# A change to a kernel

A Trainium2 kernel in raw Bass. Each change is traced through the code before it is run; then its result is given, and at the end why.

## The inputs

From the reference program:

~~~python
D_MODEL = 1024
BATCH = 1
SEQ = 256
DEPTH = 1
CHUNK = 64
N_ATTN_HEADS = 8
HEAD_DIM = 64
D_ATTN = N_ATTN_HEADS * HEAD_DIM
D_LRU = D_MODEL - D_ATTN
N_LRU_BLOCKS = 8
LRU_BLOCK = D_LRU // N_LRU_BLOCKS
CONV_WIDTH = 4
LRU_C = 8.0
N_IDX_HEADS = 8
IDX_DIM = 64
TOPK_MAX = 256
Q_BLOCK = 128
NUM_BUCKETS = 32
MAX_DISTANCE = 128
D_FF = 2816
N_MOD = 9
EPS = 1e-6
SPLIT_SIZES = (D_ATTN, D_ATTN, D_ATTN, N_IDX_HEADS * IDX_DIM, IDX_DIM, N_IDX_HEADS, D_LRU, D_LRU)
D_IN = sum(SPLIT_SIZES)
DEPTH_2 = 2
HGRN_WIDTH = D_MODEL // 4
HGRN_HEADS = HGRN_WIDTH // HEAD_DIM
HGRN_KEY_DIM = HEAD_DIM
HGRN_VAL_DIM = HEAD_DIM
HGRN_KEY_WIDTH = HGRN_HEADS * HGRN_KEY_DIM
HGRN_CHUNK = 64
ATTN_WIDTH = 3 * D_MODEL // 8
ATTN_HEADS = ATTN_WIDTH // HEAD_DIM
DILATED_PAIRS = ((128, 1), (512, 4), (2048, 16))
ATTN_BLOCK = 128
MAX_DISTANCE_2 = 2048
SSM_WIDTH = D_MODEL - HGRN_WIDTH - ATTN_WIDTH
SSM_HEADS = SSM_WIDTH // HEAD_DIM
SSM_GROUPS = 2
SSM_STATE = 128
SSM_CONV = 4
def setup_inputs(seed=0):
    out = dict(first_inputs(seed))
    for name, value in second_inputs(seed + 1).items():
        if name != "x":
            out[name + "_2"] = value
    return out
def setup_inputs(seed=0):
    import zlib
    import numpy as np
    out = dict(_drawn_inputs(seed))
    spreads = {}
    factors = {'lru_conv_b': 3.131,
     'lru_b_a': 8.0,
     'lru_b_i': 8.0,
     'hgrn_norm_w_2': 8.0,
     'q_norm_w_2': 8.0,
     'k_norm_w_2': 8.0,
     'rel_bias_2': 5.023,
     'ssm_conv_b_2': 3.081,
     'ssm_d_2': 8.0,
     'ssm_norm_w_2': 3.837,
     'ffn_norm_w_2': 8.0,
     'peer_w_query_2': 3.271,
     'peer_sub_keys_2': 3.271,
     'peer_down_2': 3.576,
     'peer_up_2': 3.219}
    for name, (base, spread) in spreads.items():
        noise = np.random.default_rng([zlib.crc32(name.encode()), seed]).standard_normal(out[name].shape)
        drawn = base * np.exp(spread * noise) if base else spread * noise
        out[name] = jnp.asarray(drawn.astype(out[name].dtype))
    for name, factor in factors.items():
        out[name] = (out[name] * factor).astype(out[name].dtype)
    return out
~~~

## The kernel

This version passes the check below. Parts that the changes do not touch are left out, as marked.

~~~python
from contextlib import ExitStack
import math
import numpy as np
import concourse.bass as bass
from concourse import mybir
AF = mybir.ActivationFunctionType
ALU = mybir.AluOpType
AX = mybir.AxisListType
F32 = mybir.dt.float32
F32R = mybir.dt.float32r
U32 = mybir.dt.uint32
T = 256
D = 1024
EPS = 1e-6
NFF = 22
NRAW = 4
NSPLIT = 3
COLS = 52896
# ... lines 19 to 31 left out
ADA_ORDER = [8 * j + k for k in range(8) for j in (1, 0)] + list(range(16, 72))
ADA_FIRST = 16
ADA_SLOTS = (10, 4)
PRE_G = {1: ("ffn1_pre_g", 0), 4: ("mix_pre_g", 1), 7: ("ffn2_pre_g", 2)}
ADA_BESIDE = (1, 4, 7, 10)
ADA_COUNT = {"ffn1": (36, 62), "mix1": (12, 11), "ffn2": (8, 48)}
def rr(ap):
    return ap.bitcast(F32R)
def by_rows(heads, per):
    even, odd = list(range(0, heads, 2)), list(range(1, heads, 2))
    return [(even[i:i + per], odd[i:i + per]) for i in range(0, len(even), per)]
def half(h):
    return slice(64 * (h % 2), 64 * (h % 2) + 64)
class Plan:
    def __init__(self, nc, ctx):
        self.nc, self.ctx = nc, ctx
        self.queue = {n: [] for n in ("pe", "act", "dve", "pool", "sp")}
# ... lines 49 to 55 left out
    def wait(self, lane, after):
        need = {}
        stack = [after]
        while stack:
            t = stack.pop()
            if t is None:
                continue
            if isinstance(t, list):
                stack.extend(t)
                continue
            need[t[0]] = max(need.get(t[0], 0), t[1])
        for s, v in need.items():
            if self.seen[lane].get(s, 0) < v:
                self.seen[lane][s] = v
                self.queue[lane].append((None, s, v))
    def put(self, lane, fn, args, kw, after, signal):
        self.wait(lane, after)
        if not signal:
            self.queue[lane].append((fn, args, kw, None, 0))
            return None
        self.queue[lane].append((fn, args, kw, self.sem[lane], 1))
        self.count[lane] += 1
        return (self.sem[lane], self.count[lane])
    def pe(self, fn, *args, after=None, signal=True, **kw):
        return self.put("pe", fn, args, kw, after, signal)
    def act(self, fn, *args, after=None, signal=True, **kw):
        return self.put("act", fn, args, kw, after, signal)
    def dve(self, fn, *args, after=None, **kw):
        return self.put("dve", fn, args, kw, after, True)
    def pool(self, fn, *args, after=None, **kw):
        return self.put("pool", fn, args, kw, after, True)
    def dma(self, lane, fn, slot, out, in_, after=None):
        self.wait(lane, after)
# ... lines 89 to 91 left out
    def now(self):
        return [(self.sem[n], self.count[n]) for n in ("pe", "act", "dve", "pool") if self.count[n]]
# ... lines 94 to 106 left out
class Free:
    def __init__(self, items, first=None):
        self.items = [(x, first) for x in items]
    def take(self):
        return self.items.pop(0)
    def give(self, x, *tokens):
        self.items.append((x, list(tokens)))
class Arena:
    def __init__(self, K, at=0, end=COLS):
# ... lines 116 to 124 left out
    def get3(self, k, n):
        return self.get(k * n).rearrange("p (k n) -> p k n", k=k)
class Weights:
    def __init__(self, P, tiles, raw, hi, lo):
        self.P, self.tiles, self.raw, self.hi, self.lo = P, tiles, raw, hi, lo
        self.nr, self.ns = len(raw), len(hi)
        self.slots = [Slot(P, f"w{k}") for k in range(self.nr)]
# ... lines 132 to 137 stand in the diff
            if k >= self.nr and k - self.nr not in self.raw_free:
                return
            s = k % self.nr
# ... lines 141 to 147 stand in the diff
        raw = self.raw[k % self.nr]
        if self.tiles[k][1]:
            self.ready[k] = (raw, None, self.loaded[k])
            self.n_split += 1
            return True
        p = self.n_pair
        if p >= self.ns and (p - self.ns) not in self.pair_free:
            return False
# ... lines 156 to 172 stand in the diff
            assert self.split()
        self.i += 1
        return (k,) + self.ready[k]
    def done(self, k, token, ahead=True):
        if self.tiles[k][1]:
            self.raw_free[k] = [token]
            self.load()
        else:
            self.pair_free[self.pair_of[k]] = [token]
        if ahead:
            self.ahead()
    def ahead(self, n=NSPLIT):
        while n and self.n_split - self.i < self.ns and self.split():
            n -= 1
class Kernel:
    def __init__(self, nc, ctx, dram, tiles, cols, consts, debug=None):
        self.nc, self.ctx, self.dram, self.debug = nc, ctx, dram, debug
        self.P = P = Plan(nc, ctx)
        self.cols, self.consts = cols, consts
        ctx.enter_context(nc.sbuf_tensor("arena", [128, COLS], F32))
        self.base = nc.sbuf_base - 4 * COLS
# ... lines 194 to 196 left out
        raw = [f.get(1024) for _ in range(NRAW)]
        hi = [f.get(1024) for _ in range(NSPLIT)]
        lo = [f.get(1024) for _ in range(NSPLIT)]
# ... lines 200 to 214 left out
        self.xn = self.tensor(self.xn_at, 2 * D).rearrange("p (t d) -> p t d", t=2)
        self.xn_free, self.xn_tok, self.sq = None, {}, {}
        banks = [ctx.enter_context(nc.psum_tensor(f"bank{k}", [128, 512], F32)) for k in range(8)]
        self.banks = Free([b[:, :] for b in banks])
# ... lines 219 to 223 left out
        self.x_tok = []
        for t in range(2):
            tok = P.dma("pool", self.dma_p, self.slot_in[2 + t], self.x[:, t], x[:, 0, t])
            self.x_tok.append([tok, tok])
        self.t_con = P.dma("pool", self.dma_p, self.slot_in[1], self.con, dram["consts"])
        self.t_par = P.dma("pool", self.dma_p, self.slot_in[0], self.par, dram["params"])
        self.W = Weights(P, tiles, raw, hi, lo)
        self.fence = self.ended = None
# ... lines 232 to 234 left out
        self.h_tok = self.h_free = None
        self.tasks = []
        P.wait("pe", [self.t_par, self.t_con])
# ... lines 238 to 245 left out
        o, n = self.consts[name]
        if o >= self.consts["_first"]:
            return self.con_hyb[:, o - self.consts["_first"]:o - self.consts["_first"] + n]
        return self.con[:, o:o + n]
    def tiny(self, n=1):
        assert self.n_small + n <= NSMALL, self.n_small
# ... lines 252 to 264 stand in the diff
    def normalise(self, t):
        P, nc = self.P, self.nc
        r, b = self.sq[t]
        self.xn_tok[t] = [P.dve(nc.vector.tensor_scalar, self.xn[:, t, 512 * m:512 * (m + 1)],
                                self.x[:, t, 512 * m:512 * (m + 1)], r, None, op0=ALU.mult,
                                after=[self.x_tok[t][m], b, self.xn_free]) for m in range(2)]
    def stage(self, name, end=COLS):
        P = self.P
        self.fence = self.ended or P.now()
        self.ended = None
        P.phase(name)
        self.n_stage += 1
        self.n_small = 0
        self.small = self.smalls[self.n_stage % 2]
        self.x_T = self.transposes(lambda t, k: self.xn[:, t, 128 * k:128 * (k + 1)], list(range(8)),
                                   lambda t, k: self.xn_tok[t][k // 4])
        self.W.ahead()
        self.W.lows = DVE_LOWS
        for lane in ("act", "dve", "pool"):
            P.wait(lane, self.fence)
        return Arena(self, self.work_at, end)
    def beside(self, *tasks, rate=1):
        self.tasks += [(task, rate) for task in tasks]
    def step(self):
        for task, rate in list(self.tasks):
# ... lines 290 to 293 left out
    def until(self, task):
        while any(t is task for t, _ in self.tasks):
# ... lines 296 to 301 left out
    def dump(self, name, ap, *tokens):
        if self.debug is not None and name in self.debug:
            t = self.P.dma("pool", self.dma_p, self.slot_dbg, self.debug[name], ap, list(tokens))
            self.P.wait("pool", t)
    def rstd(self, ss, n, scale, after):
        P, nc = self.P, self.nc
        v, r = self.tiny(n), self.tiny(n)
        a = P.dve(nc.vector.tensor_scalar, v, ss, scale, EPS, op0=ALU.mult, op1=ALU.add, after=after)
        half = self.const("minus_half").to_broadcast([128, n])
        return r, P.pool(nc.gpsimd.tensor_tensor, r, v, half, ALU.pow, after=a)
    def rstd_row(self, ss, after):
        P, nc = self.P, self.nc
        v, r = self.tiny(), self.tiny()
        a = P.dve(nc.vector.scalar_tensor_tensor, v, ss[:, 0:1], EPS, ss[:, 1:2], ALU.add, ALU.add, after=after)
        return r, P.pool(nc.gpsimd.tensor_tensor, r, v, self.const("minus_half"), ALU.pow, after=a)
    def mm3(self, out, a_hi, a_lo, b_hi, b_lo, start, stop, after=None, signal=False):
        P, mm = self.P, self.nc.tensor.matmul
        P.pe(mm, out, a_hi, b_hi, start=start, stop=False, after=after, signal=False)
        P.pe(mm, out, a_hi, b_lo, start=False, stop=False, signal=False)
        return P.pe(mm, out, a_lo, b_hi, start=False, stop=stop, signal=stop or signal)
    def transposes(self, src, chunks, tok):
        P, nc = self.P, self.nc
        n = -(-len(chunks) // 2)
        banks = [self.banks.take() for _ in range(n)]
        last = {}
# ... lines 327 to 333 left out
        self.xn_free = [last[i] for i in last]
        return [b for b, _ in banks], last
    def features(self, turned, chunks, column, work=None, dest=None, after=None):
        hhi, hlo = dest or (self.hhi, self.hlo)
        h_free = after if dest else self.h_free
        at = (lambda a, k: a[k]) if dest else (lambda a, k: a[:, k])
        P, nc = self.P, self.nc
        banks, last = turned
        n = len(banks)
        out, before, read = {}, {}, {i: [] for i in range(n)}
        full, rest = None, []
        def low():
            k, f, h = rest.pop(0)
            out[k] = P.dve(nc.vector.tensor_tensor, rr(at(hlo, k)), f, at(hhi, k), ALU.subtract, after=h)
            full.give(f, out[k])
        for i, k in enumerate(chunks):
            b = i % n
            ps = banks[b][:, 256 * (i // n):256 * (i // n) + 256]
            s, c, tok = column(k)
            if c is None:
                kw = {} if s is None else {"scale": s}
                h = P.act(nc.scalar.activation, rr(at(hhi, k)), ps, AF.Copy,
                          after=[last[b], before.get(b), h_free], **kw)
                if s is None:
                    out[k] = P.dve(nc.vector.tensor_tensor, rr(at(hlo, k)), ps, at(hhi, k), ALU.subtract, after=h)
                else:
                    out[k] = P.dve(nc.vector.scalar_tensor_tensor, rr(at(hlo, k)), ps, s, at(hhi, k), ALU.mult,
                                   ALU.subtract, after=h)
                before[b] = out[k]
                read[b] = [out[k]]
            else:
                full = full or Free([work.get(T) for _ in range(4)])
                f, free = full.take()
# ... lines 367 to 373 stand in the diff
            low()
        for b in range(n):
            self.banks.give(banks[b], read[b])
        return out
    def linear_T(self, out, free=None):
        k, hi, lo, tok = self.W.next()
        for c in range(8):
            last = self.mm3(out, hi[:, 128 * c:128 * (c + 1)], lo[:, 128 * c:128 * (c + 1)],
                            rr(self.hhi[:, c]), rr(self.hlo[:, c]), c == 0, c == 7, [tok, self.h_tok[c], free])
        if self.step_first:
            self.step()
        self.W.done(k, last)
# ... lines 386 to 389 left out
        bank, free = self.banks.take()
# ... lines 391 to 393 left out
    def linear_N(self, cols=512):
        taken = [self.banks.take() for _ in range(2)]
        n = 1024 // cols
        for q in range(8 // n):
            k, hi, lo, tok = self.W.next()
            for i in range(n):
                c = n * q + i
                w = slice(cols * i, cols * (i + 1))
                last = [self.mm3(taken[t][0][:, 0:cols], rr(self.hhi[:, c, 128 * t:128 * (t + 1)]),
                                 rr(self.hlo[:, c, 128 * t:128 * (t + 1)]), hi[:, w], lo[:, w], c == 0, c == 7,
                                 [tok, self.h_tok[c], taken[t][1]], signal=(i == n - 1)) for t in range(2)]
            self.W.done(k, last[1])
            self.step()
        return [b for b, _ in taken], last
    def contract(self, parts, banks, first, n=8, lead=3):
        P = self.P
        def product(t, m, j, part, w, signal):
            hi, lo, tok = part
            _, whi, wlo, wtok = w
            q, c = slice(128 * t, 128 * (t + 1)), slice(512 * m, 512 * (m + 1))
            return self.mm3(banks[t][m], hi[:, q], lo[:, q], whi[:, c], wlo[:, c], j == 0, j == n - 1,
                            [tok, wtok, first], signal)
        parts = iter(parts)
        for j in range(n - lead):
            part, w = next(parts), self.W.next()
            for t in range(2):
                for m in range(2):
                    self.read_tok = product(t, m, j, part, w, t == 1 and m == 1)
            self.W.done(w[0], self.read_tok)
            self.step()
        for task, _ in self.tasks:
            self.finish(task)
        tail = [(next(parts), self.W.next()) for _ in range(lead)]
        self.W.lows = POOL_LOWS
        for t in range(2):
            last = []
            for m in range(2):
                for i, (part, w) in enumerate(tail):
                    tok = product(t, m, n - lead + i, part, w, t == 1 and m == 1)
                    if t == 1 and m == 1:
                        self.W.done(w[0], tok, False)
                last.append(tok)
            yield t, last
# ... lines 437 to 439 left out
    def ada_start(self):
        P, nc = self.P, self.nc
        self.sc = self.tensor(COLS - 1024, 1024)
        self.ada_buf = [self.tensor(COLS - 1024 * (k + 2), 1024) for k in range(ADA_SLOTS[0])]
        self.ada_slots = [Slot(P, f"ada{k}") for k in range(ADA_SLOTS[0])]
# ... lines 445 to 450 left out
        for _ in range(ADA_SLOTS[0]):
            self.ada_load("sp")
    def ada_slot(self, n):
        return n % ADA_SLOTS[0] if n < ADA_FIRST else (n - ADA_FIRST) % ADA_SLOTS[1]
# ... lines 455 to 462 left out
    def ada_tile(self):
        P, V = self.P, self.nc.vector
# ... lines 465 to 467 left out
        if n in ADA_BESIDE:
            a = P.pool(self.nc.gpsimd.tensor_tensor, w, w, self.sc, ALU.mult, after=[self.ada_loaded[n], self.sc_tok])
            used = P.act(self.nc.scalar.activation, w, w, AF.Copy, accum_out=self.mod[:, o:o + 1], after=a)
        else:
            used = P.dve(V.tensor_tensor_reduce, w, w, self.sc, 1.0, 0.0, ALU.mult, ALU.add,
# ... lines 473 to 482 left out
    def add_b_ada(self, j, k, n):
        o = 8 * j + k
        m = self.mod[:, o:o + n]
        return self.P.dve(self.nc.vector.tensor_tensor, m, m, self.col("b_ada", o, n), ALU.add,
                          after=[self.ada_cols[o + i] for i in range(n)])
    def add_scale(self, j, k, n):
        name, i = PRE_G[j]
        self.mod_tok[j] = self.P.dve(self.nc.vector.scalar_tensor_tensor, self.scales[:, i, k:k + n],
                                     self.mod[:, 8 * j + k:8 * j + k + n], 1.0, self.col(name, k, n), ALU.add, ALU.mult,
                                     after=self.mod_tok[j])
    def modulation(self, j):
        scale = self.scales[:, PRE_G[j + 1][1]]
        return lambda k: (scale[:, k:k + 1], self.mod[:, 8 * j + k:8 * j + k + 1], [self.mod_tok[j], self.mod_tok[j + 1]])
    def ada_rest(self, stage):
        n, steps = ADA_COUNT[stage]
# ... lines 498 to 501 left out
    def small_vectors(self):
        P, nc = self.P, self.nc
        V = nc.vector
# ... lines 505 to 507 left out
        lam, l1, l2, l3 = self.col("lru_lambda", 0, 4), self.tiny(4), self.tiny(4), self.tiny(4)
        a = P.act(nc.scalar.activation, l1, lam, AF.Abs)
        a = P.act(nc.scalar.activation, l2, l1, AF.Exp, scale=-1.0, after=a)
        a = P.act(nc.scalar.activation, l3, l2, AF.Ln, bias=1.0, after=a)
        l4 = self.tiny(4)
        b = P.dve(V.tensor_scalar, l4, lam, -1.0, 0.0, op0=ALU.mult, op1=ALU.max)
        yield 1
        b = P.dve(V.tensor_tensor, l4, l4, l3, ALU.add, after=[a, b])
        self.sp4_tok = P.dve(V.tensor_scalar, self.sp4, l4, 4.0, None, op0=ALU.mult, after=b)
        x0, x1 = self.col("hgrn_lower", 0, 2), self.col("hgrn_lower", 2, 2)
        m, e0, e1, s, r = (self.tiny(2) for _ in range(5))
        b = P.dve(V.tensor_tensor, m, x0, x1, ALU.max)
        b0 = P.dve(V.tensor_tensor, e0, x0, m, ALU.subtract, after=b)
        b1 = P.dve(V.tensor_tensor, e1, x1, m, ALU.subtract, after=b)
# ... lines 522 to 524 left out
        b = P.dve(V.tensor_tensor, s, e0, e1, ALU.add, after=[a0, a1])
# ... lines 526 to 528 left out
        b = P.dve(V.tensor_tensor, s, e0, e1, ALU.add, after=[b0, b1])
        c0 = P.dve(V.tensor_tensor, self.lb[:, 0:2], e0, e0, ALU.subtract, after=b0)
        c1 = P.dve(V.tensor_tensor, self.lb[:, 2:4], s, e0, ALU.subtract, after=b)
        self.lb_tok = P.dve(V.tensor_scalar, self.lb[:, 4:8], self.lb[:, 0:4], -1.0, 1.0, op0=ALU.mult, op1=ALU.add,
                            after=[c0, c1])
    def gate_row(self, j, post, factor, row):
        while j not in self.mod_tok:
            yield 1
        P, nc = self.P, self.nc
        g = self.tiny(8)
        diag = row.rearrange("p (k q) -> p k q", k=8)
# ... lines 540 to 545 left out
        self.row_tok = out = []
        for m in range(2):
            bank, free = self.banks.take()
            half = row[:, 512 * m:512 * (m + 1)]
            c = P.pe(nc.tensor.matmul, bank, self.const("ones"), half, start=True, stop=True, after=[b, free])
            d = P.act(nc.scalar.activation, half, bank, AF.Copy, after=c)
            self.banks.give(bank, d)
            out.append(d)
            yield 1
# ... lines 555 to 596 stand in the diff
                self.squares(t)
            for lane in ("act", "dve", "pool"):
                P.wait(lane, [self.t_par, self.t_con])
# ... lines 600 to 606 stand in the diff
                while self.n_ada < ADA_FIRST and ADA_ORDER[self.n_ada] % 8 < k + 4:
                    self.ada_tile()
                for j in (0, 1):
                    self.mod_tok[j] = self.add_b_ada(j, k, 4)
                self.add_scale(1, k, 4)
                if k == 4:
                    self.W.load()
                    self.W.lows = POOL_LOWS
                    self.W.ahead()
                    self.W.lows = DVE_LOWS
                    while len(self.ada_loaded) < ADA_FIRST + ADA_SLOTS[1] - 1:
                        self.ada_load("act")
            return column(k)
# ... lines 620 to 627 stand in the diff
        sg = Free([work.get(T) for _ in range(3)])
        hd = Free([work.get(T) for _ in range(3)])
        parts = []
        for j in range(NFF):
            bank, last = self.linear_pair()
            s, sfree = sg.take()
            h, hfree = hd.take()
            c = P.act(S.activation, s, bank[:, 0:256], AF.Silu, after=[last, sfree])
            d = P.dve(V.tensor_tensor, h, bank[:, 256:512], s, ALU.mult, after=[c, hfree])
            self.banks.give(bank, c, d)
            sg.give(s, d)
            u = P.act(S.activation, rr(hid_hi[:, j]), h, AF.Copy, after=d)
            l = P.dve(V.tensor_tensor, rr(hid_lo[:, j]), h, hid_hi[:, j], ALU.subtract, after=u)
            hd.give(h, u, l)
# ... lines 642 to 648 stand in the diff
        at = Arena(self, self.work_at + 80 * T)
        for i, (n, table, onehot, extra) in enumerate(((8, "rel_bias", "buckets1", None),
                                                       (6, "rel_bias_2", "buckets2", "counts2"))):
            slots = self.slot_in[9 + 3 * i:12 + 3 * i]
            scratch = self.dram[f"scratch{i + 1}"]
            oh, tab, line = at.get(384), at.get(8), at.get(384)
            ready = [P.dma("pool", self.dma_p, slots[0], oh[0:32, :], self.dram[onehot], self.fence),
# ... lines 656 to 663 left out
            c = P.pe(nc.tensor.matmul, bank[0:n, 0:384], tab[0:32, 0:n], oh[0:32, :], start=True, stop=True,
                     after=[ready, free])
            if extra is None:
                d = P.act(nc.scalar.activation, line[0:n, :], bank[0:n, 0:384], AF.Copy, after=c)
            else:
                d = P.dve(nc.vector.tensor_tensor, line[0:n, :], bank[0:n, 0:384], ex[0:n, :], ALU.add, after=[c, e])
# ... lines 670 to 674 left out
            if i == 0:
                self.line1_tok = tok
            else:
                self.line2_tok = tok
# ... lines 679 to 682 left out
    def attention(self, heads, logits, bias, v, have_v, have_room, exp_at, work, done):
        P, nc = self.P, self.nc
        V, S = nc.vector, nc.scalar
        ident = self.const("ident")
        pt_free = Free([work.get(512) for _ in range(3)])
        mx, sums, inv = ([self.tiny(heads) for _ in range(2)] for _ in range(3))
        exps, r_tok, obanks = {}, {}, {}
        def scores(t, lists):
# ... lines 691 to 700 left out
            read = [[], []]
            for h in sorted(outs):
                p = exp_at[t].get(n)
                bh, btok = bias(h, t)
                b = P.dve(V.tensor_tensor_reduce, p, outs[h], bh, -1.0, 3.0e38, ALU.add, ALU.min,
                          mx[t][:, h:h + 1], after=[last[h % 2], btok])
                c = P.act(S.activation, p, p, AF.Exp, scale=-1.0, bias=mx[t][:, h:h + 1],
                          accum_out=sums[t][:, h:h + 1], after=b)
                read[h % 2] = b
                exps[h, t] = (p, c)
                r_tok[t] = c
            for u, (bank, _) in enumerate(taken):
                self.banks.give(bank, read[u])
# ... lines 714 to 724 left out
        def product(t, part, pt, b, final):
# ... lines 726 to 733 left out
            if final:
                r = P.dve(V.reciprocal, inv[t], sums[t], after=r_tok[t])
                done(t, obank, inv[t], [c, r])
        groups = [(t, lists) for t in range(2) for lists in by_rows(heads, 512 // (128 * (t + 1)))]
        parts = []
        for t in range(2):
            todo = [(h, s) for h in range(heads) for s in range(t + 1)]
            mine = [todo[i:i + 4] for i in range(0, len(todo), 4)]
            parts += [(t, part, i == len(mine) - 1) for i, part in enumerate(mine)]
        pending = []
        while groups or parts or pending:
            if groups and (groups[0][0] == 0 or have_room()):
                scores(*groups.pop(0))
# ... lines 747 to 751 left out
            elif parts and all((h, parts[0][0]) in exps for h, _ in parts[0][1]) and len(exps) > heads:
                t, part, final = parts.pop(0)
                pending.append((t, part) + turned(t, part) + (final,))
                if len(pending) > 2:
                    product(*pending.pop(0))
                yield 1
            elif not parts:
                product(*pending.pop(0))
                yield 1
    def select(self, scores, score_tok, bias, bias_tok, out):
        P, V = self.P, self.nc.vector
        self.select_tok = [None, None]
        toks = list(score_tok)
        m8 = [self.tiny(16) for _ in range(2)]
# ... lines 766 to 771 left out
        for t in range(2):
# ... lines 773 to 775 left out
            for h in (0, 3, 6):
                m = min(3, 8 - h)
                put, engine = (P.pool, self.nc.gpsimd) if h == 6 else (P.dve, V)
                b = put(engine.tensor_tensor, out[t][:, h:h + m], bias[:, h:h + m, 256 - n:256],
                        scores[t].unsqueeze(1).to_broadcast([128, m, n]), ALU.add, after=[a, bias_tok])
# ... lines 781 to 783 left out
    def recurrence(self, xp, xp_tok, gates_w, gw_tok, gg, gg_tok, work, out):
        P, nc = self.P, self.nc
        V, S, G, PE = nc.vector, nc.scalar, nc.gpsimd, nc.tensor
        xc = work.get3(4, T)
        xc_tok = []
        for c in range(4):
            a = P.dve(V.tensor_scalar, xc[:, c], xp[:, c, 3:T + 3], self.col("lru_conv_w", 12 + c), self.col("lru_conv_b", c),
                      op0=ALU.mult, op1=ALU.add, after=xp_tok)
            for j in (2, 1, 0):
                a = P.dve(V.scalar_tensor_tensor, xc[:, c], xp[:, c, j:T + j], self.col("lru_conv_w", 4 * j + c), xc[:, c],
                          ALU.mult, ALU.add, after=a)
# ... lines 795 to 797 left out
        while not gg_tok:
# ... lines 799 to 828 left out
        mult = P.act(S.activation, th, th, AF.Exp, scale=0.5, after=ln)
# ... lines 830 to 832 left out
        hi, lo = work.get3(4, T), work.get3(4, T)
        for c in range(4):
            h_tok = P.dve(V.tensor_tensor_scan, hs[:, c], aa[:, c], ig[:, c], 0.0, ALU.mult, ALU.add,
# ... lines 836 to 839 left out
        sq = P.act(S.activation, a2, hs, AF.Square, after=[lru_tok, ln])
        yield 1
        yield 1
        bank, free = self.banks.take()
# ... lines 844 to 857 left out
        self.P.act(self.nc.scalar.preload_act_table_set, name, signal=False)
    def mix1(self):
        P, nc = self.P, self.nc
        V, S, G, PE = nc.vector, nc.scalar, nc.gpsimd, nc.tensor
        work = self.stage("mix1", COLS - 1024 * (1 + ADA_SLOTS[1]))
        self.h_free = self.fence
        self.h_tok = self.features(self.x_T, list(range(8)), self.modulation(3), work)
# ... lines 865 to 872 left out
        self.W.lows = MIX_LOWS
# ... lines 874 to 884 left out
        bank, last = self.linear_pair(1)
# ... lines 886 to 894 left out
        row = work.get(1024)
# ... lines 896 to 898 left out
        bank, free = self.banks.take()
# ... lines 900 to 935 left out
        def done(t, obank, inv, c):
# ... lines 937 to 940 left out
            ss = self.tiny(1)
# ... lines 942 to 962 left out
        banks, last = self.linear_N()
# ... lines 964 to 969 left out
        banks, first = self.four_banks()
        def parts():
# ... lines 972 to 977 left out
        self.W.lows = DVE_LOWS
        tmp = self.tensor(self.again, 4096).rearrange("p (t m d) -> p t m d", t=2, m=4)
        self.gated_residual(self.contract(parts(), banks, first), banks, row, tmp)
    def hyb(self, l):
        P, nc = self.P, self.nc
        V, S, G, PE = nc.vector, nc.scalar, nc.gpsimd, nc.tensor
        work = self.stage(f"hyb{l}")
# ... lines 985 to 987 left out
        self.h_tok = self.features(self.x_T, list(range(8)), lambda k: (self.col(f"attn_norm{l}", k), None, None))
# ... lines 989 to 992 left out
        self.W.lows = HYB_LOWS
        got = {}
        q, fg, kk, lf = (work.get3(2, T) for _ in range(4))
        bank, last = self.linear_pair()
# ... lines 997 to 1004 left out
        bank, last = self.linear_pair()
# ... lines 1006 to 1012 left out
        qk, sq, rs = work.get3(6, T), work.get3(6, T), work.get3(6, T)
# ... lines 1014 to 1034 left out
        bank, last = self.linear_pair(1)
# ... lines 1036 to 1048 left out
        def column(k):
# ... lines 1050 to 1054 left out
        def second_branch():
# ... lines 1056 to 1061 left out
            hi, lo = again.get3(3, T), again.get3(3, T)
# ... lines 1063 to 1072 left out
        banks, last = self.linear_N()
# ... lines 1074 to 1077 left out
        banks, last = self.linear_N()
# ... lines 1079 to 1100 left out
        xs, sx_tok = xp, {}
# ... lines 1102 to 1129 left out
        banks, last = self.linear_N(256)
# ... lines 1131 to 1141 left out
        def parts():
# ... lines 1143 to 1151 left out
        banks, first = self.four_banks()
        self.residual(banks, self.contract(parts(), banks, first))
    def hgrn_levels(self, q, q_tok, kk, k_tok, lf, lf_tok, con_tok, A, work, got):
        P, nc = self.P, self.nc
        V, S, G, PE = nc.vector, nc.scalar, nc.gpsimd, nc.tensor
# ... lines 1157 to 1167 left out
        def operands(h):
# ... lines 1169 to 1174 left out
            halves = lambda a: a.rearrange("p (n u j) -> p n u j", u=2, j=h)
# ... lines 1176 to 1222 left out
        for h in (0, 1, 2, 4, 8, 16, 32, 64, 128):
            pending.append((h,) + operands(h))
            yield 1
            if len(pending) > 1:
                product(*pending.pop(0))
        product(*pending.pop(0))
        got["A"] = [a_tok, d_tok]
    def hgrn_output(self, A, vh, vh_tok, work, got):
        P, nc = self.P, self.nc
        V, S, G, PE = nc.vector, nc.scalar, nc.gpsimd, nc.tensor
        while "A" not in got:
            yield 1
        yield 1
        bank, free = self.banks.take()
# ... lines 1237 to 1244 left out
        sq, ss = work.get(512), self.tiny(8)
        a = P.act(S.activation, sq, bank, AF.Square, after=m)
        yield 1
        b = P.dve(V.tensor_reduce, ss, sq.rearrange("p (g d) -> p g d", d=64), AX.X, ALU.add, after=a)
        r, b = self.rstd(ss, 8, 1.0 / 64, b)
        yield 1
        a = P.dve(V.tensor_tensor, sq.rearrange("p (g d) -> p g d", d=64), bank.rearrange("p (g d) -> p g d", d=64),
                  r.unsqueeze(2).to_broadcast([128, 8, 64]), ALU.mult, after=b)
        self.banks.give(bank, a)
        got["gated"] = sq, a
    def decays(self, l, dtT, dt_t, work, got):
        P, nc = self.P, self.nc
        V, S, G, PE = nc.vector, nc.scalar, nc.gpsimd, nc.tensor
        ident, ut, su = self.const("ident"), self.const("upto"), self.const("later")
        dtv, e1, e2, la = (self.tiny(12) for _ in range(4))
        bank, free = self.banks.take()
# ... lines 1261 to 1264 left out
        a = P.dve(V.tensor_tensor, d3, bank[:, 0:64].rearrange("p (t h) -> p t h", t=2)[:, :, 0:6],
                  self.col(f"dt_bias{l}", 0, 6).unsqueeze(1).to_broadcast([128, 2, 6]), ALU.add, after=m)
        self.banks.give(bank, a)
        b = P.act(S.activation, e1, dtv, AF.Abs, after=a)
        b = P.act(S.activation, e1, e1, AF.Exp, scale=-1.0, after=b)
        b = P.act(S.activation, e1, e1, AF.Ln, bias=1.0, after=b)
        ea = self.tiny(6)
# ... lines 1272 to 1274 left out
        dt_tok = P.dve(V.tensor_tensor, dtv, e1, e2, ALU.add, after=[b, c])
# ... lines 1276 to 1281 left out
        for pair in range(3):
# ... lines 1283 to 1297 left out
            h2 = slice(2 * pair, 2 * pair + 2)
# ... lines 1299 to 1304 left out
    def state_space(self, l, xs, sx_tok, sz, z_tok, mix, mix_free, work, got):
        P, nc = self.P, self.nc
        V, S, G, PE = nc.vector, nc.scalar, nc.gpsimd, nc.tensor
# ... lines 1308 to 1310 left out
        while not all(c in sx_tok for c in (3, 4, 5, 6)):
# ... lines 1312 to 1314 left out
        for g in range(2):
            bank, free = self.banks.take()
            Bm, Cm = xs[:, 3 + g, 0:T], xs[:, 5 + g, 0:T]
# ... lines 1318 to 1326 left out
        while not all(c in sx_tok for c in (0, 1, 2)):
            yield 1
        yield 1
        for hh in range(6):
            if hh == 2:
                for t in range(2):
                    bank, free = self.banks.take()
                    for c in range(3):
                        m = P.pe(PE.transpose, bank[:, 128 * c:128 * (c + 1)], xs[:, c, 128 * t:128 * (t + 1)], ident,
# ... lines 1336 to 1349 left out
        while len(z_tok) < 3:
            yield 1
        sums = {}
        for t in range(2):
# ... lines 1354 to 1359 left out
            a = P.dve(V.tensor_tensor, dx[:, t], bank[:, 0:384], dx[:, t], ALU.add, after=[m, dx_tok[t]])
            self.banks.give(bank, a)
            sums[t] = P.dve(V.tensor_tensor, dx[:, t], dx[:, t], sz[:, t], ALU.mult, after=[a, z_tok])
        for t in range(2):
            ss = self.tiny(2)
            for g in range(2):
                b = P.act(S.activation, sz[:, t, 192 * g:192 * (g + 1)], dx[:, t, 192 * g:192 * (g + 1)], AF.Square,
                          accum_out=ss[:, g:g + 1], after=[sums[t]])
            r, b = self.rstd(ss, 2, 1.0 / 192, b)
            for g in range(2):
                c = P.dve(V.tensor_scalar, mix[:, t, 640 + 192 * g:640 + 192 * (g + 1)], dx[:, t, 192 * g:192 * (g + 1)],
                          r[:, g:g + 1], None, op0=ALU.mult, after=[b, mix_free])
            got["ssm", t] = c
# ... lines 1373 to 1388 stand in the diff
        self.stage(f"peer{l}")
        C = self.tensor(self.work_at, 128 * T).rearrange("p (n t) -> p n t", n=128)
        beyond = Arena(self, self.work_at + 128 * T)
        keep = beyond.get3(3, T)
        temp = Free([beyond.get3(2, T)])
        waiting = Free([beyond.get3(8, 32) for _ in range(2)])
        late = Arena(self, self.work_at + 64 * T)
        self.h_free = self.fence
        self.h_tok = self.features(self.x_T, list(range(8)), lambda k: (self.col(f"ffn_norm{l}", k), None, None))
        save = self.dram["save"]
        x_saved = P.dma("act", S.dma_start, self.slot_x, save, self.x, [self.x_tok, self.fence])
# ... lines 1400 to 1402 left out
        self.W.lows = HYB_LOWS
# ... lines 1404 to 1407 left out
        self.W.lows = SEARCH_LOWS
# ... lines 1409 to 1413 left out
        def gates():
# ... lines 1415 to 1430 left out
            def product(t, o1, o2, ready):
                bank, free = self.banks.take()
                for j in range(4):
                    m = P.pe(PE.matmul, bank[:, 128 * j:128 * (j + 1)], o2[:, j], o1[:, j], start=True, stop=True,
                             after=[ready, free])
# ... lines 1436 to 1438 left out
            def store(t, bank, m):
                if t % 32 == 0:
                    at["first"] = at["tiles"]
                    at["waiting"], at["free"] = waiting.take()
                k = at["first"]
# ... lines 1444 to 1458 left out
            for t in range(0, T + 16, 4):
                if done and (len(done) > 1 or t >= T):
                    store(*done.pop(0))
                if made:
                    done.append(product(*made.pop(0)))
# ... lines 1464 to 1466 left out
            while done:
                store(*done.pop(0))
        def put(n, bank, last):
            done = 32 * (at["groups"] // 8)
            some = done + 32 if at["groups"] % 8 else done
            src = bank.rearrange("p (n t) -> p n t", n=2)
            dst = C[:, n:n + 2]
            tok = []
            if some < T:
                a = P.act(S.activation, dst[:, :, some:], src[:, :, some:], AF.Gelu_apprx_tanh,
                          after=[last, self.search_tok if n >= 64 else None])
                tok.append(a)
            if some > done:
                k = n - at["first"]
                a = P.act(S.activation, at["waiting"][:, k:k + 2], src[:, :, done:some], AF.Gelu_apprx_tanh,
                          after=[last, at["free"]])
                tok.append(a)
            raw_tok[0] = [raw_tok[0] if not tok else None, tok]
            if done:
                e, free = temp.take()
                a = P.act(S.activation, e[:, :, 0:done], src[:, :, 0:done], AF.Gelu_apprx_tanh, after=[last, free])
                b = P.dve(V.tensor_tensor, dst[:, :, 0:done], e[:, :, 0:done], dst[:, :, 0:done], ALU.mult,
                          after=[a, gate_tok[0]])
                temp.give(e, b)
                tok = [a]
                last_tok[0] = b
            self.banks.give(bank, a)
            at["tiles"] = n + 2
# ... lines 1495 to 1498 left out
        def part(n):
            hi, hf = his.take()
            lo, lf = los.take()
            src = flat(C[:, 4 * n:4 * n + 4])
            a = P.act(S.activation, rr(flat(hi)), src, AF.Copy, after=[gate_tok[0], last_tok[0], hf])
            b = P.dve(V.tensor_tensor, rr(flat(lo)), src, flat(hi), ALU.subtract, after=[a, lf])
            return hi, lo, [a, b]
        gate = None
        for n in range(0, 128, 2):
            bank, last = self.linear_pair()
            if gate is None and not self.tasks:
                self.W.lows = GATE_LOWS
# ... lines 1511 to 1513 left out
            put(n, bank, last)
            if n == 124:
                self.until(gate)
                self.step_first = False
                self.W.lows = HYB_LOWS
                ready = [part(0)]
# ... lines 1520 to 1523 left out
        ready.append(part(1))
        banks, first = self.four_banks()
        xn_read = []
        def parts():
            for n in range(32):
                hi, lo, tok = ready.pop(0)
                for i in range(4):
                    yield rr(hi[:, i]), rr(lo[:, i]), tok
                if n:
                    his.give(hi, self.read_tok)
                    los.give(lo, self.read_tok)
                else:
                    back = P.dma("act", S.dma_start, self.slot_x, self.x, save, [x_saved, self.read_tok])
                    self.x_tok = [[back, back] for _ in range(2)]
                if n + 2 < 32:
                    ready.append(part(n + 2))
# ... lines 1540 to 1542 left out
        self.residual(banks, self.contract(parts(), banks, first, n=128), final=l == 1)
    def search(self, late, qT, sk, q_tok, sk_tok, keep):
        P, nc = self.P, self.nc
        V, S, PE = nc.vector, nc.scalar, nc.tensor
# ... lines 1547 to 1552 left out
        ended = None
        for t in range(2):
# ... lines 1555 to 1634 left out
            ended = P.act(S.activation, keep[:, :, 128 * t:128 * (t + 1)], bank[:, 0:384].rearrange("p (j t) -> p j t", j=3),
# ... lines 1636 to 1640 left out
def build_program(nc, dram, tiles, cols, consts, stages=STAGES, debug=None):
    with ExitStack() as ctx:
        K = Kernel(nc, ctx, dram, tiles, cols, consts, debug)
        P = K.P
        K.ada_start()
        if stages[0] != "ffn1":
            for lane in ("act", "dve", "pool"):
                P.wait(lane, [K.t_par, K.t_con])
# ... lines 1649 to 1675 left out
        if stages != STAGES:
            P.wait("sp", list(K.ada_loaded.values()) + [K.line1_tok, K.line2_tok])
        P.wait("sp", P.dma("sp", nc.sync.dma_start, K.slot_in[7], dram["out"].rearrange("b (t p) d -> p (b t) d", p=128),
# ... lines 1679 to 1735 left out
def constants():
    one = {}
    p, f = np.arange(128)[:, None], np.arange(128)[None, :]
    parts, at, where = [], 0, {"_n": 0}
# ... lines 1740 to 1760 left out
    first = where["reset64"][0]
# ... lines 1762 to 1780 left out
def prepare(inputs):
# ... lines 1782 to 1802 left out
    for l in range(2):
        w = a["w_in_2"][l]
        hq, hf, hi, hg, aq, ak, av, sz, sx, sd = np.split(
# ... lines 1806 to 1819 left out
    cols, parts = {"_n": 0}, []
    def put(name, v):
        cols[name] = cols["_n"]
        cols["_n"] += v.shape[1]
        parts.append(v)
    def column(name, v):
        put(name, v.reshape(-1, 128).T)
    def row(name, v):
# ... lines 1828 to 1847 left out
def kernel(**inputs):
# ... lines 1849 to 1853 left out
    for name, a in arrays.items():
        feed[f"in_{name}_dram"] = a
        dram[name] = nc.dram_tensor(f"in_{name}_dram", a.shape, mybir.dt.from_np(a.dtype), kind="ExternalInput").ap()
    for name, n in (("scratch1", 8), ("scratch2", 6)):
        dram[name] = nc.dram_tensor(name, (129, n, 384), F32, kind="Internal").ap()
    dram["save"] = nc.dram_tensor("save", (128, 2, D), F32, kind="Internal").ap()
    dram["out"] = nc.dram_tensor("out_0_dram", (1, T, D), F32, kind="ExternalOutput").ap()
# ... lines 1861 to 1864 left out
~~~

## The check

Each version is built for the chip and then run in the instruction-level simulator with its race detector on. The run must end, and the outputs must be finite and agree with the reference within bounds. A version can fail by a data race, a semaphore race, a deadlock, NaN or inf, wrong values, a read of memory that it has not written, or a refusal by the build. The simulator fills memory that was never written with NaN and refuses most reads of bytes that still belong to an earlier tile.

## Change 1, to the kernel above

~~~diff
--- before.py
+++ after.py
@@ -132,6 +132,7 @@
         self.loaded, self.raw_free, self.pair_free, self.ready, self.pair_of = {}, {}, {}, {}, {}
         self.n_load = self.n_split = self.n_pair = self.i = 0
         self.lows = DVE_LOWS
+        self.held = []
     def load(self):
         while self.n_load < len(self.tiles):
             k = self.n_load
@@ -141,7 +142,7 @@
             self.loaded[k] = self.P.dma("sp", self.P.nc.sync.dma_start, self.slots[s], self.raw[s],
                                         self.tiles[k][0], self.raw_free.get(k - self.nr))
             self.n_load += 1
-    def split(self):
+    def split(self, hold=False):
         P, nc, k = self.P, self.P.nc, self.n_split
         if k >= self.n_load:
             return False
@@ -156,17 +157,29 @@
         hi, lo = self.hi[p % self.ns], self.lo[p % self.ns]
         free = self.pair_free.get(p - self.ns)
         a = P.act(nc.scalar.activation, rr(hi), raw, AF.Copy, after=[self.loaded[k], free])
-        if self.lows[p % len(self.lows)] == "pool":
-            b = P.pool(nc.gpsimd.tensor_tensor, rr(lo), raw, hi, ALU.subtract, after=[a, free])
-        else:
-            b = P.dve(nc.vector.tensor_tensor, rr(lo), raw, hi, ALU.subtract, after=[a, free])
+        tokens = [a]
+        engine = self.lows[p % len(self.lows)]
+        def low():
+            put, e = (P.pool, nc.gpsimd) if engine == "pool" else (P.dve, nc.vector)
+            tokens.append(put(e.tensor_tensor, rr(lo), raw, hi, ALU.subtract, after=[a, free]))
+            self.raw_free[k] = tokens
+            self.load()
         self.pair_of[k] = p
-        self.ready[k] = (rr(hi), rr(lo), [a, b])
-        self.raw_free[k] = [a, b]
+        self.ready[k] = (rr(hi), rr(lo), tokens)
         self.n_pair += 1
         self.n_split += 1
-        self.load()
+        if hold:
+            self.held.append(low)
+        else:
+            low()
         return True
+    def rounded(self, n):
+        while n and self.n_split - self.i < self.ns and self.split(True):
+            n -= 1
+    def rests(self, n=NSPLIT):
+        while n and self.held:
+            self.held.pop(0)()
+            n -= 1
     def next(self):
         k = self.i
         while k not in self.ready:
@@ -252,13 +265,15 @@
         a = self.small[:, self.n_small:self.n_small + n]
         self.n_small += n
         return a
-    def squares(self, t):
-        P, nc = self.P, self.nc
-        ss = self.tiny(2)
-        a = [P.act(nc.scalar.activation, self.xn[:, t, 512 * m:512 * (m + 1)], self.x[:, t, 512 * m:512 * (m + 1)],
-                   AF.Square, scale=1.0 / 32, accum_out=ss[:, m:m + 1], after=[self.x_tok[t][m], self.xn_free])
-             for m in range(2)]
-        self.sq[t] = ss, a
+    def squares(self, t, halves=(0, 1)):
+        P, nc = self.P, self.nc
+        if 0 in halves:
+            self.sq[t] = self.tiny(2), []
+        ss, a = self.sq[t]
+        for m in halves:
+            c = slice(512 * m, 512 * (m + 1))
+            a.append(P.act(nc.scalar.activation, self.xn[:, t, c], self.x[:, t, c], AF.Square, scale=1.0 / 32,
+                           accum_out=ss[:, m:m + 1], after=[self.x_tok[t][m], self.xn_free]))
     def root(self, t):
         ss, a = self.sq[t]
         self.sq[t] = self.rstd_row(ss, a)
@@ -367,7 +382,7 @@
                 a = P.act(nc.scalar.activation, f, ps, AF.Identity, scale=s, bias=c, after=[last[b], free, tok])
                 h = P.dve(nc.vector.tensor_copy, rr(at(hhi, k)), f, after=[a, h_free])
                 rest.append((k, f, h))
-                if len(rest) == 2:
+                if len(rest) == 2 or i == 0:
                     low()
                 read[b] = [a]
         while rest:
@@ -555,42 +570,49 @@
     def gated_residual(self, sums, banks, row, tmp):
         P, nc = self.P, self.nc
         V = nc.vector
-        y, ss, sq = {}, {}, {}
-        def read(t, last):
-            ss[t] = self.tiny(2)
-            sq[t] = [P.act(nc.scalar.activation, tmp[:, t, 2 + m], banks[t][m], AF.Square, scale=1.0 / 32,
-                           accum_out=ss[t][:, m:m + 1], after=last[m]) for m in range(2)]
-            y[t] = [times(t, 0)]
-            r = self.rstd_row(ss[t], sq[t])
-            y[t].append(times(t, 1))
-            return r
+        y, ss, sq = {}, [self.tiny(2) for _ in range(2)], {}
+        (_, last0), (_, last1) = sums
+        last = last0, last1
+        def square(t, m):
+            sq[t, m] = P.act(nc.scalar.activation, tmp[:, t, 2 + m], banks[t][m], AF.Square, scale=1.0 / 32,
+                             accum_out=ss[t][:, m:m + 1], after=last[t][m])
         def times(t, m):
-            a = P.dve(V.tensor_tensor, tmp[:, t, m], banks[t][m], row[:, 512 * m:512 * (m + 1)], ALU.mult,
-                      after=[sq[t][m], self.row_tok[m]])
-            self.banks.give(banks[t][m], a)
-            return a
+            y[t, m] = P.dve(V.tensor_tensor, tmp[:, t, m], banks[t][m], row[:, 512 * m:512 * (m + 1)], ALU.mult,
+                            after=[sq[t, m], self.row_tok[m]])
+            self.banks.give(banks[t][m], y[t, m])
         def add(t, r, b):
             for m in range(2):
                 xs = self.x[:, t, 512 * m:512 * (m + 1)]
                 self.x_tok[t][m] = P.dve(V.scalar_tensor_tensor, xs, tmp[:, t, m], r, xs, ALU.mult, ALU.add,
-                                         after=[b, y[t][m], self.x_tok[t][m]])
-            self.squares(t)
-        for t, last in sums:
-            r, b = read(t, last)
-            if t == 0:
-                add(0, r, b)
+                                         after=[b, y[t, m], self.x_tok[t][m]])
+        square(0, 0)
+        square(0, 1)
+        square(1, 0)
+        times(0, 0)
+        r, b = self.rstd_row(ss[0], [sq[0, 0], sq[0, 1]])
+        times(0, 1)
+        add(0, r, b)
+        times(1, 0)
+        self.squares(0)
         self.root(0)
+        square(1, 1)
+        self.W.rounded(2)
+        r, b = self.rstd_row(ss[1], [sq[1, 0], sq[1, 1]])
+        times(1, 1)
+        self.W.rests(1)
         add(1, r, b)
         self.normalise(0)
+        self.squares(1)
+        self.W.rounded(1)
         self.root(1)
+        self.W.rests()
         self.normalise(1)
         self.ended = P.now()
-        self.W.ahead(1)
     def ffn(self, name, j0):
         P, nc = self.P, self.nc
         V, S = nc.vector, nc.scalar
-        first = name == "ffn1"
-        if first:
+        first_stage = name == "ffn1"
+        if first_stage:
             for _ in range(6):
                 self.ada_tile()
             for t in range(2):
@@ -600,7 +622,7 @@
             for t in range(2):
                 self.root(t)
                 self.normalise(t)
-        work = self.stage(name, COLS - 1024 * (1 + ADA_SLOTS[0 if first else 1]))
+        work = self.stage(name, COLS - 1024 * (1 + ADA_SLOTS[0 if first_stage else 1]))
         column = self.modulation(j0)
         def at_start(k):
             if k % 4 == 0:
@@ -620,8 +642,8 @@
         hid_hi, hid_lo = work.get3(NFF, T), work.get3(NFF, T)
         row = work.get(1024)
         self.h_free = self.fence
-        self.h_tok = self.features(self.x_T, list(range(8)), at_start if first else column, work)
-        if first:
+        self.h_tok = self.features(self.x_T, list(range(8)), at_start if first_stage else column, work)
+        if first_stage:
             self.beside(self.small_vectors(), self.bias_lines())
         tasks = [self.ada_rest(name), self.gate_row(j0 + 2, name + "_post_g", 0.5, row)]
         self.beside(*tasks)
@@ -642,7 +664,9 @@
             parts.append((rr(hid_hi[:, j]), rr(hid_lo[:, j]), [u, l]))
         banks, first = self.four_banks()
         tmp = work.get(4096).rearrange("p (t m d) -> p t m d", t=2, m=4)
-        sums = self.contract(parts, banks, first, NFF)
+        sums = list(self.contract(parts, banks, first, NFF))
+        if first_stage:
+            P.wait("act", [self.line1_tok, self.line2_tok])
         self.gated_residual(sums, banks, row, tmp)
     def bias_lines(self):
         P, nc = self.P, self.nc
@@ -1373,16 +1397,29 @@
         yield 1
     def residual(self, banks, sums, final=False):
         P, V = self.P, self.nc.vector
-        for t, last in sums:
-            for m in range(2):
-                xs = self.x[:, t, 512 * m:512 * (m + 1)]
-                d = P.dve(V.tensor_tensor, xs, banks[t][m], xs, ALU.add, after=[last[m], self.x_tok[t]])
-                self.banks.give(banks[t][m], d)
-                self.x_tok[t][m] = d
-            if not final:
-                self.squares(t)
-                self.root(t)
-                self.normalise(t)
+        (_, last0), (_, last1) = sums
+        last = last0, last1
+        def add(t, m):
+            xs = self.x[:, t, 512 * m:512 * (m + 1)]
+            d = P.dve(V.tensor_tensor, xs, banks[t][m], xs, ALU.add, after=[last[t][m], self.x_tok[t]])
+            self.banks.give(banks[t][m], d)
+            self.x_tok[t][m] = d
+        for t, m in ((0, 0), (0, 1), (1, 0)):
+            add(t, m)
+        if final:
+            add(1, 1)
+            return
+        self.squares(0)
+        self.root(0)
+        self.squares(1, (0,))
+        self.W.rounded(1)
+        add(1, 1)
+        self.squares(1, (1,))
+        self.normalise(0)
+        self.root(1)
+        self.W.rests(1)
+        self.normalise(1)
+        self.ended = P.now()
     def peer(self, l):
         P, nc = self.P, self.nc
         V, S, G, PE = nc.vector, nc.scalar, nc.gpsimd, nc.tensor
~~~

### Trace

1. The diff, in order. Weights gets a `held` list. `split` gains `hold`, which defers the `lo` subtraction, `raw_free[k]` and `load()` into a closure; `rounded` and `rests` drive it. `squares` takes `halves`. `features` runs `low()` also at `i == 0`. `gated_residual` is reordered over four PSUM banks, `tmp` and `x`, and its closing `self.W.ahead(1)` goes. `ffn` renames `first` to `first_stage`, lists the sums, and adds an ACT wait on `line1_tok` and `line2_tok`. `residual` is reordered and sets `self.ended`.

2. Held splits: can a consumer take a weight without waiting for its `lo`? `self.ready[k] = (rr(hi), rr(lo), tokens)` holds the list object, and `tokens` has only `[a]` until `low()` runs. `wait` flattens the list when an instruction is put, so a matmul put before `low()` would miss `b`. In `gated_residual`, the sequence is `rounded(2)`, `rests(1)`, `rounded(1)`, `rests()`. At most three closures are held, and the last call has n=NSPLIT=3, so the list is empty at `self.ended`. In `residual`, `rounded(1)` is followed by `rests(1)`. No `W.next()` lies between either pair, because the sums have already been unpacked. The first consumer is in the next stage, when `tokens` is `[a, b]`.

3. The closures themselves. `raw`, `hi`, `lo`, `a`, `free`, `k` and `engine` are locals of one `split` call, so two held closures do not share them. `engine` is fixed from `p` at the split, before any change of `lows`. `put(e.tensor_tensor, rr(lo), raw, hi, ...)` keeps the old operands, all in SBUF, so GpSimd and VectorE remain legal.

4. Raw buffers: may a load overwrite a raw tile whose subtraction is still held? `load` stops when `k - self.nr not in self.raw_free`. `raw_free[k]` is now set inside `low()`, to `[a, b]`. With NRAW=4 and two tiles held, say 8 and 9, tile 12 cannot be requested until tile 8's `low()` ran, and its DMA then waits on both reads. `held.pop(0)` is FIFO, so `raw_free` fills in order. If fewer tiles are loaded, `k >= self.n_load` makes `split` return False and `rounded` simply stops. One load per slot is outstanding as before, since the next starts only after readers that waited for the previous one.

5. Pair buffers: three tail weights use all three pairs. `self.W.done(w[0], tok, False)` at t=1, m=1 sets `pair_free` for each with a signalled PE token. The new splits run after the contract is exhausted, and `free = self.pair_free.get(p - self.ns)` is waited on by both `a` and `b`. A pair whose matmul has not been put is refused by the `not in self.pair_free` test.

6. Exhausting `contract` early. `(_, last0), (_, last1) = sums` asks for two items and a third that ends the generator. Each `last` is appended per m; the final tail product has `stop` true, and `mm3` uses `signal=stop or signal`, so all four tokens exist, including t=1, m=0. The PE queue has the same order as before; ACT and DVE work moves behind it only in build order. The bank give order stays (0,0), (0,1), (1,0), (1,1).

7. PSUM collisions. The PSUM page of the Trainium skill counts a ScalarE read beside a VectorE read of one bank and quadrant as a collision. Could `square(1, 0)` meet `times(0, 0)`? They use different banks. On one bank, `times` waits `sq[t, m]`, and ACT does not touch that bank afterwards. `square` waits `last[t][m]`, the end of that bank's PE group. `banks.give(..., y[t, m])` follows the ACT read through `sq`. This is closed by `after=[sq[t, m], self.row_tok[m]]`.

8. `gated_residual` data by hand. DVE runs times(0,0), the rstd add for t=0, times(0,1), add(0) on two halves, times(1,0), and so on. `add(0, r, b)` waits `y[0, m]`, which exist, and `b`, the pool power. `squares(0)` reads `x[:,0]` after `x_tok[0][m]`, just renewed by `add`. `rstd_row(ss[1], ...)` comes after `square(1, 1)`, so `sq[1, 1]` exists. `root(1)` comes after `squares(1)`, and `normalise(1)` after `root(1)`. `tmp[:, t, 2 + m]` is junk for the square and `tmp[:, t, m]` the product; they do not overlap.

9. `squares` by halves. In `residual`, `squares(1, (0,))` creates `tiny(2)` and the list, and adds the half-0 token. `add(1, 1)` writes only columns 512 to 1023 of `x[:,1]`, while the square reads columns 0 to 511. Then `squares(1, (1,))` reuses `ss` and waits `x_tok[1][1]`, renewed. Is `root(1)` after both? Yes, so `ss[:,0:1]` and `ss[:,1:2]` are both written and both tokens are waited on. `root(0)` rewrites only `self.sq[0]`. The writes to `xn` wait on `xn_free` as before; the half-0 square already depended only on `x_tok[1][0]`, so no wait has been lost. In `peer`, the lines around `xn_read` are left out; every `next(parts)` already precedes the first tail product, so `xn_free` and `x_tok` are in the same state at `squares(0)` as before.

10. Small vectors: `ss` for both t is now taken before the contract in `mix1`, but the number of `tiny` calls is unchanged, so the NSMALL assertion sees the same total.

11. `self.ended = P.now()` in `residual`. Does the fence drop work? It is taken after `normalise(1)` and after the held `lo`; the printed callers end with `residual`. `stage` uses it in place of its own `P.now()`, with no printed work put between. The final call returns without setting it; no stage follows a final residual. In `gated_residual` the weight splits now come before `ended`, so the fence grows rather than shrinks.

12. The removed `W.ahead(1)`: does something now have no split? `stage` calls `self.W.ahead()`, and `next` falls back on `assert self.split()`, so splitting goes on; the removed call carried no wait.

13. `ffn` names. `first` was overwritten by `banks, first = self.four_banks()`; the new test after that line uses `first_stage`, which keeps its boolean. `at_start` does not read either. Do `line1_tok` and `line2_tok` exist there? `bias_lines` sets them as a task beside; `contract` steps 22-3=19 times plus the linear phase, then calls `self.finish(task)`. The bodies of `step` and `finish` are left out. The attributes are read after that point, and `list(...)` has already run the generator. The added wait concerns transfers already queued, so it can only delay ACT. No earlier instruction in the build waits on a later one, so no cycle arises.

14. `features`: at `i == 0`, `rest` holds one item, `low()` pops it and gives `f` back with its DVE token. At i=1 there is one item, at i=2 two and one pops, up to i=7, with `while rest` draining the last. At most two of four `f` buffers are pending, and each reuse waits for `out[k]`. The subtraction waits on `h`, which waits on `a`. Every `out[k]` is still filled.

15. Weighing. No lost wait, collision or unset name was found. The riskiest new access is a matmul reading `lo` of a held split, closed by `self.W.rests()` before `self.ended`, and by `rests(1)` matching `rounded(1)` in `residual`. The remaining doubt lies in the left-out bodies of `finish` and of the parts around `xn`. The forecast is that the version passes.

Verdict before the run: it passes the check (chance of passing: 88 in 100).

### Result

The version passed the check.

## Why change 1 passed

A near version failed with a data race:

~~~text
RaceCondition: Single-core race (core 0)
WRITE(sb55_103) without proper synchronization with prior op READ(sb53_101) that updates dma_in12 to 32, but this WRITE only waited on dma_in12 >= 16. The prior op is SDMA packets on SWDGE queue 0 (qPoolDynamic) engines 0,1,2,3,4,5 (#11 on engine 0).
Prior Instruction I-2692 :  PL DMACopy wait:S[sem_dve_ffn1]>=70 out=[dt.float32@scratch2_set:[[384, 6], [1, 384]]] in=[dt.float32@sb53_101_set:[[384, 6], [1, 384]]] queue=qPoolDynamic mode=Copy oob_is_err=True cce_op=AluOpType.bypass single_packet=False ant_dge_precooked=False  update:S[dma_in12]+=16
[cut]
~~~

From that version to this one:

~~~diff
--- before.py
+++ after.py
@@ -612,6 +612,6 @@
         P, nc = self.P, self.nc
         V, S = nc.vector, nc.scalar
-        first = name == "ffn1"
-        if first:
+        first_stage = name == "ffn1"
+        if first_stage:
             for _ in range(6):
                 self.ada_tile()
@@ -623,5 +623,5 @@
                 self.root(t)
                 self.normalise(t)
-        work = self.stage(name, COLS - 1024 * (1 + ADA_SLOTS[0 if first else 1]))
+        work = self.stage(name, COLS - 1024 * (1 + ADA_SLOTS[0 if first_stage else 1]))
         column = self.modulation(j0)
         def at_start(k):
@@ -643,6 +643,6 @@
         row = work.get(1024)
         self.h_free = self.fence
-        self.h_tok = self.features(self.x_T, list(range(8)), at_start if first else column, work)
-        if first:
+        self.h_tok = self.features(self.x_T, list(range(8)), at_start if first_stage else column, work)
+        if first_stage:
             self.beside(self.small_vectors(), self.bias_lines())
         tasks = [self.ada_rest(name), self.gate_row(j0 + 2, name + "_post_g", 0.5, row)]
@@ -665,5 +665,7 @@
         banks, first = self.four_banks()
         tmp = work.get(4096).rearrange("p (t m d) -> p t m d", t=2, m=4)
-        sums = self.contract(parts, banks, first, NFF)
+        sums = list(self.contract(parts, banks, first, NFF))
+        if first_stage:
+            P.wait("act", [self.line1_tok, self.line2_tok])
         self.gated_residual(sums, banks, row, tmp)
     def bias_lines(self):
~~~

The easiest place to break is the end of `ffn1`. `bias_lines` has a DMA that reads the `line` buffer into scratch. The stage fence is `self.ended = P.now()`, and `now` lists only "pe", "act", "dve" and "pool" counts: a DMA still in flight is not in it. `tmp` in `ffn1` itself reuses those bytes, and the squares of `gated_residual` write it before that fence is even taken.

The near version lacks the line `P.wait("act", [self.line1_tok, self.line2_tok])`. Its message shows this: the DMACopy reading `sb53_101` into `scratch2` raises `dma_in12` to 32, while the later write to `sb55_103` had waited only for 16. That 16 is likely the earlier load of `oh` on `slots[0]`, which for i = 1 is `slot_in[12]`.

In the passing version ACT waits for both tokens first. Every ACT instruction of `gated_residual`, its squares into `tmp` among them, queues behind that wait, and the ACT count in `self.ended` implies that the scratch copies have finished too. `stage` makes act, dve and pool wait for that fence.

`list(self.contract(...))` places the wait after `self.finish(task)` has run the tasks, so the tokens exist. That `line2_tok` includes this copy is likely; its assignment is partly left out. Nor do the printed lines show what ordered the copy before change 1. The deciding rule comes from the code and the message.

On a chip. No chip run of this version is shown, and a pass in the simulator leaves that open.

The trace in hindsight. The pass was forecast, but the line that mattered was misjudged. Step 13 says the added wait "can only delay ACT". In fact it holds the ACT squares of `gated_residual`, which write `tmp` over the `line` buffer, until the scratch copies have finished. Step 11 asked about the fence without noting that `P.now()` omits DMA tokens, and step 15 named the `lo` of a held split as the riskiest access instead.

Step 12's "the removed call carried no wait" is false: a split it makes puts instructions that wait for `self.loaded[k]` and `free`.

Steps 9 and 13 rested on left-out lines. The result settles the doubt over `finish` and the lines around `xn`.

To carry over. When a stage fence is built from engine counts only, check each DMA that still reads a work buffer at the stage's end. Find the wait that brings its completion into one of those counts.
